# A change to a kernel

A Trainium2 kernel in raw Bass. Each change is traced through the code before it is run; then its result is given, and at the end why.

## The inputs

From the reference program:

~~~python
D_MODEL = 1024
BATCH = 1
SEQ = 256
DEPTH = 2
GRID_W = 64
CTX_LEN = 256
N_MIXERS = 2
N_HYENA = (DEPTH + N_MIXERS - 1) // N_MIXERS
N_MLSTM = DEPTH // N_MIXERS
N_SUB = 3
N_MOD = 3 * N_SUB
D_FF = 2816
NORM_EPS = 1e-6
POS_BASE = 10000.0
HY_ORDER = 2
HY_SHORT = 3
HY_EMB = 33
HY_BANDS = (HY_EMB - 1) // 2
HY_FILT_HIDDEN = 64
HY_DECAY_SLOW = -math.log(1e-2) / 1.5
HY_DECAY_FAST = -math.log(1e-2) / 0.3
ML_INNER = 2 * D_MODEL
ML_HEADS = 4
ML_HEAD_DIM = ML_INNER // ML_HEADS
ML_QKV_BLOCK = 4
ML_CONV = 3
ML_CHUNK = 64
ML_NORM_EPS = 1e-5
ML_FGATE_BIAS_LO = 3.0
ML_FGATE_BIAS_HI = 6.0
kernel_name = 'hyena_mlstm_macaron_dit'
~~~

The reference program's inputs, by name, type and shape:

~~~text
x: float32 [1, 256, 1024]
c: float32 [1, 1024]
ctx: float32 [1, 256, 1024]
c_ctx: float32 [1024]
ada_w: float32 [2, 1024, 9216]
ada_b: float32 [2, 9216]
norm_g: float32 [2, 3, 1024]
final_g: float32 [1024]
ffn_w_in: float32 [2, 2, 1024, 5632]
ffn_w_out: float32 [2, 2, 2816, 1024]
hy_w_in: float32 [1, 1024, 3072]
hy_b_in: float32 [1, 3072]
hy_conv_w: float32 [1, 3, 3072]
hy_conv_b: float32 [1, 3072]
hy_f_w1: float32 [1, 33, 64]
hy_f_b1: float32 [1, 64]
hy_f_w2: float32 [1, 64, 64]
hy_f_b2: float32 [1, 64]
hy_f_w3: float32 [1, 64, 4096]
hy_f_b3: float32 [1, 4096]
hy_f_freq: float32 [1, 2, 64]
hy_log_decay: float32 [1, 2, 2, 1024]
hy_skip: float32 [1, 2, 1024]
hy_w_out: float32 [1, 1024, 1024]
hy_b_out: float32 [1, 1024]
ml_w_up: float32 [1, 1024, 4096]
ml_conv_w: float32 [1, 3, 2048]
ml_conv_b: float32 [1, 2048]
ml_w_q: float32 [1, 512, 4, 4]
ml_w_k: float32 [1, 512, 4, 4]
ml_w_v: float32 [1, 512, 4, 4]
ml_w_gate: float32 [1, 6144, 16]
ml_b_gate: float32 [1, 16]
ml_norm_g: float32 [1, 2048]
ml_skip: float32 [1, 2048]
ml_w_down: float32 [1, 2048, 1024]
~~~

## The kernel

This version passes the check below. Parts that the changes do not touch are left out, as marked.

~~~python
import math
from contextlib import ExitStack
import numpy as np
import concourse.bass as bass
from concourse import mybir
F32 = mybir.dt.float32
F32R = mybir.dt.float32r
ALU = mybir.AluOpType
ACT = mybir.ActivationFunctionType
P = 128
D = 1024
KT = D // P
CTX = 256
LAT = 256
TOK = CTX + LAT
# ... lines 16 to 21 left out
INNER = 2 * D
HEADS = 4
DH = INNER // HEADS
HT = DH // P
IT = INNER // P
FILT = 64
# ... lines 28 to 34 left out
G_HYIN, G_HYOUT, G_MLUP, G_MLDN = 33, 45, 115, 131
# ... lines 36 to 46 left out
def build(nc, dram):
    at, n_vec = column_places()
    with ExitStack() as ctx:
# ... lines 50 to 57 left out
        def sem(name):
            return ctx.enter_context(nc.semaphore(name))
# ... lines 60 to 78 left out
        ident = fixed("ident", [P, P])
# ... lines 80 to 85 left out
        def col(name, i=0, n=1):
            return vec[:, at[name] + i:at[name] + i + n]
# ... lines 88 to 120 left out
        xs = over("xs", [P, IT, LAT], scr_at + 16384)
# ... lines 122 to 125 left out
        zs = over("zs", [P, IT, LAT], scr_at + 32768)
        row_i = over("row_i", [P, 2, TOK], tmp_at)
        row_f = over("row_f", [P, 2, TOK], tmp_at + 4096)
        row_c = over("row_c", [P, 2, TOK], ada_at)
# ... lines 130 to 136 left out
        ht = [over(f"ht{j}", [P, INNER], act_at + 8192 + 16384 * j) for j in range(2)]
        pt = over("pt", [P, 2, 4, P], act_at + 16384)
        pc = over("pc", [P, TOK], act_at + 20480)
        acols = over("acols", [P, 256], act_at + 22528)
        ym = over("ym", [P, IT, LAT], scr_at)
        out_sb = over("out_sb", [P, KT, LAT], scr_at)
        ps = ctx.enter_context(nc.psum_tensor("ps", [P, 8, 512], F32))
        s_const, s_tok, s_pos = sem("const_loaded"), sem("tokens_loaded"), sem("pos_loaded")
        s_mlp, s_w3, s_decay, s_fdft = sem("mlp_loaded"), sem("w3_loaded"), sem("decay_loaded"), sem("filter_dft_loaded")
        s_dft, s_bdt, s_mask, s_out = sem("dft_loaded"), sem("gate_w_loaded"), sem("mask_loaded"), sem("out_stored")
        w_loaded = [sem("w_loaded0"), sem("w_loaded1")]
        w_hi_done, w_lo_done, w_used = sem("w_hi_done"), sem("w_lo_done"), sem("w_used")
        ada_loaded = [sem("ada_loaded0"), sem("ada_loaded1")]
        ada_used, ada_evac, ada_cols, ada_mods = sem("ada_used"), sem("ada_evac"), sem("ada_cols"), sem("ada_mods")
        cond_zero, cond_ready = sem("cond_zero"), sem("cond_ready")
        h_ready, sq_ready, ss_done, std_ready = sem("h_ready"), sem("sq_ready"), sem("ss_done"), sem("std_ready")
        rstd_ready, diag_ready, rb_ready = sem("rstd_ready"), sem("diag_ready"), sem("rb_ready")
        tn_ready, uhi_ready, u_ready = sem("tn_ready"), sem("uhi_ready"), sem("u_ready")
        sq_added, in_free = sem("sq_added"), sem("in_free")
        coef_ready, silu_done, mul_done = sem("coef_ready"), sem("silu_done"), sem("mul_done")
        in_hi, in_lo, y_done = sem("in_hi"), sem("in_lo"), sem("y_done")
        f_pe, f_act, f_dve = sem("filter_pe"), sem("filter_act"), sem("filter_dve")
        pad_zero, pad_ready, conv_step = sem("pad_zero"), sem("pad_ready"), sem("conv_step")
        t_done, t_evac, fwd_done, fwd_evac = sem("t_done"), sem("t_evac"), sem("fwd_done"), sem("fwd_evac")
        pw_done, inv_done, z_done, hy_step = sem("pw_done"), sem("inv_done"), sem("z_done"), sem("hy_step")
        comb_step = sem("comb_step")
        masked = sem("masked")
        bd_loaded = [sem("bd_loaded0"), sem("bd_loaded1")]
        xm_ready, xc_step, xc_ready, xs_done = sem("xm_ready"), sem("xc_step"), sem("xc_ready"), sem("xs_done")
        kq_done, kq_evac, v_done, v_evac, qkv_done = (
            sem("kq_done"), sem("kq_evac"), sem("v_done"), sem("v_evac"), sem("qkv_done"))
        sc_done, sc_evac, z_evac = sem("sc_done"), sem("sc_evac"), sem("z_evac")
        sel_done, row_act, row_dve = sem("sel_done"), sem("row_act"), sem("row_dve")
        rcol_done, rcol_ready, bc_done, a_dve, a_exp = (
# ... lines 171 to 184 stand in the diff
        ACT_F = {s: i + 1 for i, s in enumerate(
            ["sin0", "sin1", "decay0", "window0"]
            + [f"{s}{u + (s in ('decay', 'window'))}" for u in range(4)
               for s in ("squares", "decay", "window", "re", "im", "sums") if u < 3 or s not in ("decay", "window")]
            + ["std"])}
        DVE_F = {s: i + 1 for i, s in enumerate(
            ["ones_row"] + [f"arg{g}_{k}" for g in range(2) for k in range(7)]
            + [f"{s}{u}" for u in range(4) for s in ("taps", "sum", "diff", "half", "all")] + ["rstd"])}
        A_STEPS = 9
        R = slice(0, HEADS)
        block = ctx.enter_context(nc.Block())
        @block.sync
        def _(sp):
# ... lines 198 to 203 left out
            def load_pairs(g, n):
                with sp.Fori(0, n) as i:
# ... lines 206 to 213 left out
            sp.dma_start(ident[:], dram["ident"]).then_inc(s_const, 16)
# ... lines 215 to 248 left out
            sp.wait_ge(out_ready, KT)
# ... lines 250 to 252 left out
        def _(pool):
# ... lines 254 to 262 left out
            pool.wait_ge(row_dve, ROW["g"])
            for it in range(8):
                hd, jt = it // 2, it % 2
                pool.wait_ge(sc_evac, hd + 1)
                pool.tensor_tensor(score_b[:, hd, jt], score[:, hd, jt, LATC], mask[:, 1, jt], ALU.mult).then_inc(masked, 1)
                pool.wait_ge(masked, 2 * it + 1)
                pool.tensor_tensor(score[:, hd, jt, LATC], score[:, hd, jt, LATC], mask[:, 0, jt],
                                   ALU.mult).then_inc(masked, 1)
        @block.scalar
        def _(act):
            def split_w(g, i=0):
                if g >= N_BLOCKS:
                    return
                act.wait_ge(w_loaded[g % 2], 16 * (g // 2 + 1) + 16 * i)
                if g >= 2:
                    act.wait_ge(w_used, g - 1 + 2 * i)
                act.activation(w_hi[:, g % 2, :], w_raw[:, g % 2, :], ACT.Copy).then_inc(w_hi_done, 1)
            def squares(n, cols):
                act.activation(col("warm"), col("one"), ACT.Sqrt)
                for m in range(KT):
# ... lines 283 to 288 left out
                act.activation(cols4[:, 0, 0:w], ps[:, 0, 0:w], ACT.Sqrt, bias=col("eps_norm")).then_inc(std_ready, 1)
            def affine(n, cols):
                act.wait_ge(ada_mods, ADA_PAIRS * n + 2)
                for k in range(KT):
                    act.wait_ge(tn_ready, 8 * n + k + 1)
                    for c, cd in SEQS:
                        if c.start >= cols.start:
                            last = act.activation(act_hi[:, k, c], tn[:, k % 4, c], ACT.Identity,
                                                  bias=mods[:, 24 * n + k, cd:cd + 1])
                    last.then_inc(uhi_ready, 1)
            def ffn_in(f, cols, first_out):
                g0 = G_FFN[f]
                def step(p, i=0):
# ... lines 302 to 305 left out
                    split_w(g0 + 2 * p + 2, i)
                    if p == NFI - 1:
                        first_out()
                    split_w(g0 + 2 * p + 3, i)
                step(0)
                with act.Fori(0, NFI - 2) as i:
                    step(1, i)
                step(NFI - 1)
            def out_proj(o, cols, src, first_ready):
                g0, nb = OUT_BLOCKS[o], OUT_N[o]
                def split_in(b, i=0):
                    if b < 2:
# ... lines 318 to 323 stand in the diff
                    split_w(g0 + b + 2, i)
                    if b + 2 < nb:
                        split_in(b + 2, i)
                def first():
# ... lines 328 to 334 stand in the diff
                            step(1, i)
                    for b in range(2 * loops, nb - 1):
                        step(b)
                return first, rest
            act.wait_ge(s_mlp, 32)
            act.wait_ge(cond_zero, 1)
            act.activation(cond_pad[:, :, 0:2], col("cond", 0, 16).rearrange("p (k c) -> p k c", c=2),
# ... lines 342 to 345 left out
            def windows(u):
# ... lines 347 to 349 left out
                act.activation(e, e, ACT.Exp).then_inc(f_act, 1)
# ... lines 351 to 353 left out
                for dr in range(2):
                    for t in range(2):
                        last = act.activation(window[:, dr, t], e[:, dr], ACT.Exp, scale=col("neg_t", t))
# ... lines 357 to 376 left out
            act.activation(rnorm[:], rnorm[:], ACT.Sqrt, bias=col("eps_filt")).then_inc(f_act, 1)
# ... lines 378 to 389 left out
            def hy_in(j, i=0):
                for t in range(2):
# ... lines 392 to 398 left out
                    act.activation(pad[:, t, :, 1:257],
                                   ps[:, 2 * (j % 2) + t, :].rearrange("p (s n) -> p s n", s=2), ACT.Identity,
                                   bias=vec[:, bass.ds(at["hy_b_in"] + tile + 4 * i, 1)]).then_inc(pad_ready, 1)
# ... lines 402 to 422 left out
            split_w(G_FFN[1] + 1)
            ffn(1, 2, ALLC)
            affine(3, ALLC)
            split_w(G_FFN[2] + 1)
            ffn(2, 3, ALLC)
            affine(4, ALLC)
            split_w(G_MLUP + 1)
            for j in range(8):
                for t in range(2):
# ... lines 432 to 434 left out
                    if t == 0:
                        act.wait_ge(w_used, G_MLUP + j + 1)
# ... lines 437 to 441 left out
                split_w(G_MLUP + j + 2)
# ... lines 443 to 445 left out
                for t in range(2):
                    tile = 2 * j + t
                    act.wait_ge(kq_done, tile + 1)
                    act.activation(q_head[:, tile % HT, :], ps[:, 5, 0:LAT], ACT.Copy)
                    act.activation(k_head[:, tile % HT, :], ps[:, 4, :], ACT.Copy).then_inc(kq_evac, 1)
# ... lines 451 to 472 stand in the diff
                z_step(3, i)
            act.wait_ge(row_dve, ROW["m"])
            act.activation(row_c[R], row_d[R], ACT.Exp, scale=-1.0).then_inc(row_act, 1)
            act.wait_ge(rcol_done, 1)
            act.activation(acols[:, 0:16], ps[:, 6, 0:16], ACT.Copy, scale=-1.0)
            act.activation(acols[:, 16:32], ps[:, 6, 16:32], ACT.Copy).then_inc(rcol_ready, 1)
            act.wait_ge(rcol_ready, 1)
            def weights(it):
                hd, jt = it // 2, it % 2
# ... lines 482 to 484 left out
                for dr in range(2):
                    c = (dr * 2 + jt) * HEADS + hd
                    act.activation(pd[it % 2][:, dr, :], ps[:, 4 - 2 * (hd % 2) + dr, :], ACT.Exp,
                                   bias=acols[:, c:c + 1]).then_inc(a_exp, 1)
            def values(it):
# ... lines 490 to 495 stand in the diff
                    values(it - 2)
                if it < 7:
                    weights(it + 1)
                act.wait_ge(pt_done, it + 1)
                if it >= 2:
# ... lines 501 to 513 stand in the diff
            affine(5, LATC)
            split_w(G_FFN[3] + 1)
            ffn(3, 5, LATC)
        @block.vector
        def _(dve):
            def split_w(g, i=0):
                if g >= N_BLOCKS:
                    return
                dve.wait_ge(w_hi_done, g + 1 + 2 * i)
                dve.tensor_tensor(w_lo[:, g % 2, :], w_raw[:, g % 2, :], w_hi[:, g % 2, :].bitcast(F32),
                                  ALU.subtract).then_inc(w_lo_done, 1)
# ... lines 525 to 529 left out
            def ada_bias(q):
                dve.wait_ge(ada_cols, q + 1)
                b = vec[:, bass.ds(at["ada_b"] + 4 * q, 4)].rearrange("p (a b) -> p a b", b=1)
                dve.tensor_tensor(mods[:, bass.ds(4 * q, 4), :], ps[:, 5, 0:8].rearrange("p (a b) -> p a b", b=2),
                                  b.to_broadcast([P, 4, 2]), ALU.add).then_inc(ada_mods, 1)
            def coefs(n):
                dve.wait_ge(ada_mods, ADA_PAIRS * (n + 1))
                g = col("norm_g", 8 * n, 8).rearrange("p (a b) -> p a b", b=1).to_broadcast([P, KT, 2])
                dve.scalar_tensor_tensor(coef_a[:, n], mods[:, 24 * n + 8:24 * n + 16, :], 1.0, g,
                                         ALU.add, ALU.mult).then_inc(coef_ready, 1)
                dve.tensor_scalar(coef_g[:, n], mods[:, 24 * n + 16:24 * n + 24, :], 1.0 if n % 3 == 1 else 0.5,
                                  None, ALU.mult).then_inc(coef_ready, 1)
            def norm(n, cols, final=False, pair=None):
                w = (cols.stop - cols.start) // P
                if n > 0:
                    split_w(NORM_BLOCKS[n])
                dve.wait_ge(std_ready, n + 1)
                dve.reciprocal(cols4[:, 1, 0:w], cols4[:, 0, 0:w]).then_inc(rstd_ready, 1)
                dve.wait_ge(rstd_ready, n + 1)
                for t in range(w):
                    last = dve.tensor_scalar(diag[:, t, :], ident[:], cols4[:, 1, t:t + 1], None, ALU.mult)
# ... lines 551 to 562 left out
                for k in range(KT):
                    if final:
                        dve.scalar_tensor_tensor(out_sb[:, k, :], h[:, k, cols], col("final_g", k), ps[:, 6, cols],
                                                 ALU.mult, ALU.mult).then_inc(out_ready, 1)
# ... lines 567 to 581 left out
            def add_squares(n, m, cols):
# ... lines 583 to 585 left out
                dve.tensor_tensor(sq_sum[:, cols], sq[:, 0, cols] if m == 1 else sq_sum[:, cols],
                                  sq[:, m % 2, cols], ALU.add).then_inc(sq_added, 1)
            def ffn_in(f, cols, first_out, q0=0, n_ada=0):
                g0 = G_FFN[f]
                def step(p, i=0, ada=False):
# ... lines 591 to 597 left out
                    dve.tensor_tensor(hidden[:, bass.ds(2 * p + 2 * i, 2), cols], silu_g[:, :, cols],
                                      ps[:, 2:4, cols], ALU.mult).then_inc(mul_done, 1)
                    split_w(g0 + 2 * p + 3, i)
# ... lines 601 to 603 left out
                if n_ada > 1:
                    with dve.Fori(0, n_ada - 1) as i:
                        step(1, i, True)
                first = max(n_ada, 1)
                if first < NFI - 1:
                    with dve.Fori(0, NFI - 1 - first) as i:
                        step(first, i)
                step(NFI - 1)
            def out_proj(o, cols):
                g0, nb = OUT_BLOCKS[o], OUT_N[o]
                def split_in(b, src, i=0):
                    dve.wait_ge(in_hi, IN_BEFORE[o] + b + 1 + 2 * i)
                    s = 2 * (b % 2)
                    dve.tensor_tensor(act_lo[:, s:s + 2, cols], src(b, i), act_hi[:, s:s + 2, cols].bitcast(F32),
                                      ALU.subtract).then_inc(in_lo, 1)
                if o == 1:
                    src = lambda b, i: hyp[:, 2 * b:2 * b + 2, :]
                elif o == 4:
                    src = lambda b, i: ym[:, bass.ds(2 * b + 4 * i, 2), :]
                else:
                    src = lambda b, i: hidden[:, bass.ds(2 * b + 4 * i, 2), cols]
                def step(b, i=0):
                    split_w(g0 + b + 2, i)
                    if b + 2 < nb:
                        split_in(b + 2, src, i)
                def first():
                    split_in(0, src)
                    split_in(1, src)
# ... lines 632 to 638 stand in the diff
                            step(1, i)
                    for b in range(2 * loops, nb - 2):
                        step(b)
                    dve.wait_ge(coef_ready, 2 * o + 2)
                    for m in range(KT):
                        dve.wait_ge(y_done, 8 * o + m + 1)
                        for c, cd in SEQS:
                            if c.start >= cols.start:
                                last = dve.scalar_tensor_tensor(h[:, m, c], ps[:, m, c], coef_g[:, o, m, cd:cd + 1],
                                                                h[:, m, c], ALU.mult, ALU.add)
# ... lines 649 to 651 left out
                    add_squares(o + 1, KT - 1, cols)
# ... lines 653 to 667 left out
            for stage in range(2):
                n = DVE_F[f"arg{stage}_0"] - 1
                dve.wait_ge(f_pe, PE_F[f"mlp{stage}"])
                bias = col("f_b1" if stage == 0 else "f_b2")[0:FILT]
                dve.tensor_scalar(X, ps[0:FILT, 2, 0:256], bias, col("f_freq", stage)[0:FILT],
                                  ALU.add, ALU.mult).then_inc(f_dve, 1)
                dve.wait_ge(f_dve, n + 1)
                dve.tensor_scalar(N, X, 1.0 / two_pi, magic, ALU.mult, ALU.add).then_inc(f_dve, 1)
                dve.wait_ge(f_dve, n + 2)
                dve.tensor_scalar(N, N, magic, None, ALU.subtract).then_inc(f_dve, 1)
                dve.wait_ge(f_dve, n + 3)
                dve.scalar_tensor_tensor(X, N, -c1, X, ALU.mult, ALU.add).then_inc(f_dve, 1)
                dve.wait_ge(f_dve, n + 4)
                dve.scalar_tensor_tensor(X, N, -c2, X, ALU.mult, ALU.add).then_inc(f_dve, 1)
                dve.wait_ge(f_dve, n + 5)
                dve.scalar_tensor_tensor(X, N, -c3, X, ALU.mult, ALU.add).then_inc(f_dve, 1)
# ... lines 684 to 688 left out
            for u in range(4):
# ... lines 690 to 701 left out
                dve.tensor_tensor(fsd[:, 0], fk[:, 0], fk[:, 1], ALU.add).then_inc(f_dve, 1)
                dve.tensor_tensor(fsd[:, 1], fk[:, 0], fk[:, 1], ALU.subtract).then_inc(f_dve, 1)
# ... lines 704 to 707 left out
                dve.tensor_tensor(fsq[:, 0], fsq[:, 0], fsq[:, 1], ALU.add).then_inc(f_dve, 1)
                dve.wait_ge(f_dve, DVE_F[f"half{u}"])
                dve.tensor_tensor(fsq[:, 0, 0], fsq[:, 0, 0], fsq[:, 0, 1], ALU.add).then_inc(f_dve, 1)
# ... lines 711 to 716 left out
                if u < 2:
                    for m in range(4 * u, 4 * u + 4):
                        dve.tensor_tensor(h[:, m, LATC], h[:, m, LATC], pos[:, m, :], ALU.add).then_inc(h_ready, 1)
# ... lines 720 to 724 left out
            dve.reciprocal(rnorm[:], rnorm[:]).then_inc(f_dve, 1)
# ... lines 726 to 731 left out
            def conv(dst, t, w0, wn, b0, tile, i, per, step_sem):
# ... lines 733 to 735 left out
                dve.tensor_scalar(dst, pad[:, t, :, 1:257], c(w0 + wn), c(b0), ALU.mult, ALU.add).then_inc(step_sem, 1)
                dve.wait_ge(step_sem, n + 1)
                dve.scalar_tensor_tensor(dst, pad[:, t, :, 0:256], c(w0), dst, ALU.mult, ALU.add).then_inc(step_sem, 1)
                dve.wait_ge(step_sem, n + 2)
                dve.scalar_tensor_tensor(dst, pad[:, t, :, 2:258], c(w0 + 2 * wn), dst,
                                         ALU.mult, ALU.add).then_inc(step_sem, 1)
# ... lines 742 to 766 left out
            def pointwise(st):
# ... lines 768 to 783 left out
                dve.tensor_tensor(zi, zi, pwb[:], ALU.add).then_inc(pw_done, 1)
            def gate(st):
# ... lines 786 to 802 left out
                dve.tensor_tensor(v, gate_t[:], x, ALU.mult).then_inc(z_done, 1)
# ... lines 804 to 812 left out
            split_w(G_FFN[1] + 1)
            ffn(1, 2, ALLC, q0=20, n_ada=10)
            norm(3, ALLC, pair=30)
            split_w(G_FFN[2] + 1)
            dve.wait_ge(s_bdt, 64)
            for kind in range(3):
                w = w4[:, kind].rearrange("p t (j a) -> p t j a", a=1).to_broadcast([P, IT, 4, 16])
                ins = dve.tensor_tensor(wg4[:, kind], wg4[:, kind], w, ALU.mult)
            ins.then_inc(comb_step, 1)
            dve.wait_ge(comb_step, 1)
            for kind in range(3):
                ins = dve.tensor_tensor(wg4[:, kind, :, 0:2], wg4[:, kind, :, 0:2], wg4[:, kind, :, 2:4], ALU.add)
            ins.then_inc(comb_step, 1)
            dve.wait_ge(comb_step, 2)
            for kind in range(3):
                ins = dve.tensor_tensor(wg4[:, kind, :, 0], wg4[:, kind, :, 0], wg4[:, kind, :, 1], ALU.add)
            ins.then_inc(comb_step, 1)
            dve.wait_ge(comb_step, 3)
            dve.tensor_tensor(w_comb[:, :, 0], wg4[:, 0, :, 0], wg4[:, 1, :, 0], ALU.add)
# ... lines 832 to 834 left out
            split_w(G_MLUP + 1)
            dve.memset(pad[:], 0.0).then_inc(pad_zero, 1)
            for j in range(8):
# ... lines 838 to 844 left out
                    conv(dst, t, at["ml_conv_w"], 16, at["ml_conv_b"], tile, 0, 0, xc_step)
                split_w(G_MLUP + j + 2)
                for t in range(2):
                    tile = 2 * j + t
                    dve.wait_ge(xc_ready, tile + 1)
# ... lines 850 to 868 stand in the diff
                for dr in range(2):
                    for part, c in enumerate((slice(0, CTX), slice(CTX, TOK))):
                        def view(x):
                            return x[:, ::-1] if dr else x
                        if part == 0:
                            init = 0.0
                        else:
                            init = out[R, dr, CTX - 1:CTX] if dr == 0 else out[R, dr, 0:1]
                            dve.wait_ge(row_dve, ROW[steps_of[2 * dr]])
                        s = view(src[R, dr, c])
                        dve.tensor_tensor_scan(view(out[R, dr, c]), s, zeros if second is None else s, init,
                                               op, op).then_inc(row_dve, 1)
# ... lines 881 to 892 stand in the diff
            def stats(it):
                dve.wait_ge(pv_evac, it + 1)
                hv = ht[it % 2][:, it // 2 * DH:(it // 2 + 1) * DH]
# ... lines 896 to 901 stand in the diff
                qn = acols[:, 32 + 2 * it:34 + 2 * it]
                qn_b = acols[:, 168 + it:169 + it]
                rd = acols[:, 48 + 2 * it:50 + 2 * it]
                p = pd[it % 2]
                dve.wait_ge(masked, 2 * it + 2)
                dve.wait_ge(a_exp, 2 * it + 1)
                dve.scalar_tensor_tensor(p[:, 0, :], p[:, 0, :], 1.0, score[:, hd, jt, :], ALU.min, ALU.mult,
                                         accum_out=qn[:, 0:1]).then_inc(a_dve, 1)
                dve.wait_ge(a_exp, 2 * it + 2)
                dve.scalar_tensor_tensor(p[:, 1, 0:CTX], p[:, 1, 0:CTX], 1.0, score[:, hd, jt, 0:CTX], ALU.min, ALU.mult,
                                         accum_out=qn[:, 1:2]).then_inc(a_dve, 1)
                dve.scalar_tensor_tensor(p[:, 1, LATC], p[:, 1, LATC], 1.0, score_b[:, hd, jt], ALU.min, ALU.mult,
                                         accum_out=qn_b).then_inc(a_dve, 1)
                dve.wait_ge(a_dve, n + 3)
                dve.tensor_tensor(qn[:, 1:2], qn[:, 1:2], qn_b, ALU.add).then_inc(a_dve, 1)
                dve.wait_ge(a_dve, n + 4)
                dve.scalar_tensor_tensor(rd, qn, -1.0, qn, ALU.mult, ALU.max).then_inc(a_dve, 1)
                dve.wait_ge(a_dve, n + 5)
                dve.tensor_tensor(rd, rd, rc[:, 1, :, jt, hd], ALU.max).then_inc(a_dve, 1)
                dve.wait_ge(a_dve, n + 6)
                dve.reciprocal(rd, rd).then_inc(a_dve, 1)
                dve.wait_ge(a_dve, n + 7)
                if it > 0:
                    dve.wait_ge(pt_done, it)
# ... lines 926 to 950 stand in the diff
            norm(5, LATC)
            split_w(G_FFN[3] + 1)
            ffn(3, 5, LATC)
            norm(6, LATC, final=True)
        @block.tensor
        def _(pe):
# ... lines 957 to 961 left out
            def in_block(g, i, bank, cols, norm_n=None, frees=False):
# ... lines 963 to 966 left out
                for k in range(KT):
                    if norm_n is not None:
                        pe.wait_ge(u_ready, 8 * norm_n + k + 1)
                    for t in range(2):
                        c = slice(t * P, t * P + P)
                        mm = product(ps[:, bank + t, cols], (wh[:, k, c], wl[:, k, c]),
                                     (act_hi[:, k, cols], act_lo[:, k, cols]), k == 0, k == KT - 1)
# ... lines 974 to 997 left out
            def square_sums(n, cols, block_done=False):
                pe.wait_ge(sq_added, 7 * n + KT - 1)
# ... lines 1000 to 1019 left out
            def ffn_in(f, n, cols, q0=0, n_ada=0, turned=None):
                g0 = G_FFN[f]
                def step(p, i=0, ada=False):
# ... lines 1023 to 1025 left out
                    if p == 0 and turned is not None:
# ... lines 1027 to 1035 left out
                if n_ada > 1:
                    with pe.Fori(0, n_ada - 1) as i:
                        step(1, i, True)
                first = max(n_ada, 1)
                if first < NFI - 1:
                    with pe.Fori(0, NFI - 1 - first) as i:
                        step(first, i)
                step(NFI - 1)
            def out_proj(o, cols, pairs, pair=None):
                g0, nb = OUT_BLOCKS[o], OUT_N[o]
# ... lines 1046 to 1051 left out
                    wl = w_lo[:, sw, :].rearrange("p (k c) -> p k c", c=D)
                    return lambda k, m: ((wh[:, k, m * P:m * P + P], wl[:, k, m * P:m * P + P]),
                                         (act_hi[:, 2 * s + k, cols], act_lo[:, 2 * s + k, cols]))
                def step(b, i=0):
                    pe.wait_ge(w_lo_done, g0 + b + 1 + 2 * i)
# ... lines 1057 to 1070 stand in the diff
                        step(2, i)
                for b in range(1 + 2 * loops, nb - 1):
                    step(b)
                b = nb - 1
                pe.wait_ge(w_lo_done, g0 + b + 1)
                pe.wait_ge(in_lo, IN_BEFORE[o] + b + 1)
                ops = operands(b)
                for m in range(KT):
# ... lines 1079 to 1202 left out
            def qkv(j):
                for t in range(2):
# ... lines 1205 to 1223 left out
                    pe.matmul(ps[0:16, 7, :], w_comb[:, tile, 0, :], xc[:, t, :], start=tile == 0, stop=tile == IT - 1,
                              skip_group_check=True)
                    pe.matmul(ps[32:48, 7, :], w_comb[:, tile, 1, :], pad[:, t, :, 1:257], start=tile == 0,
                              stop=tile == IT - 1, skip_group_check=True).then_inc(qkv_done, 1)
            up(0)
            for j in range(8):
                up(j + 1)
                qkv(j)
                if j % 2:
                    hd = j // 2
                    pe.wait_ge(kq_evac, HT * (hd + 1))
                    for jt in range(2):
                        for k in range(HT):
                            mm = pe.matmul(ps[:, 4 + jt, :], q_head[:, k, jt * P:jt * P + P], k_head[:, k, :],
                                           start=k == 0, stop=k == HT - 1)
                    mm.then_inc(sc_done, 1)
            up(9)
            pe.wait_ge(row_dve, ROW["gsum1"])
            pe.wait_ge(sc_evac, HEADS)
            pe.wait_ge(v_evac, IT)
            for g in range(2):
                if g == 1:
                    pe.wait_ge(sel_done, 1)
                for r in range(4):
                    a = slice(32 * g, 32 * g + 16)
                    mm = pe.matmul(ps[R, 4 + r, :], ident[a, 32 * g + 4 * r:32 * g + 4 * r + 4], gsum[a, :],
                                   start=g == 0, stop=g == 1)
                mm.then_inc(sel_done, 1)
            def z_block(j, i):
                pe.wait_ge(z_evac, j - 1 + 2 * i)
                in_block(G_MLUP + 8 + j, i, 2 * (j % 2), LATC)
# ... lines 1255 to 1261 stand in the diff
                        o0 = ((q * 2 + dr) * 2 + jt) * HEADS
                        mm = pe.transpose(ps[:, 6, o0:o0 + HEADS], rows[R, dr, CTX + jt * P:CTX + jt * P + P],
                                          ident[R, 0:HEADS])
            mm.then_inc(rcol_done, 1)
            pe.wait_ge(z_evac, 8)
            def spread(hd):
                if hd >= 2:
                    pe.wait_ge(a_exp, 4 * (hd - 1))
                for dr in range(2):
                    mm = pe.matmul(ps[:, 4 - 2 * (hd % 2) + dr, :], ident[R, hd:hd + 1].to_broadcast([HEADS, P]),
                                   row_g[R, dr, :], start=True, stop=True)
                mm.then_inc(bc_done, 1)
            def turn_p(it):
                pe.wait_ge(a_dve, A_STEPS * (it + 1))
                if it >= 2:
                    pe.wait_ge(pt_evac, it - 1)
                elif it == 0:
                    pe.wait_ge(rcol_ready, 1)
# ... lines 1280 to 1285 stand in the diff
            for it in range(8):
                hd = it // 2
                if it < 7:
# ... lines 1289 to 1294 stand in the diff
                for q in range(4):
# ... lines 1296 to 1308 stand in the diff
def constants():
    f = np.float32
    n = CTX
    t = np.arange(n, dtype=f)
    t_norm = (t / f(n - 1)).astype(f)
# ... lines 1314 to 1329 left out
    return {"t_norm": t_norm, "feats": feats, "dft_f": fwd.astype(f), "dft_i": inv.astype(f),
            "pos": emb.astype(f).T.reshape(KT, P, LAT).transpose(1, 0, 2), "mask": mask}
def lay_out(x, c, ctx, c_ctx, ada_w, ada_b, norm_g, final_g, ffn_w_in, ffn_w_out, hy_w_in, hy_b_in, hy_conv_w,
            hy_conv_b, hy_f_w1, hy_f_b1, hy_f_w2, hy_f_b2, hy_f_w3, hy_f_b3, hy_f_freq, hy_log_decay, hy_skip,
            hy_w_out, hy_b_out, ml_w_up, ml_conv_w, ml_conv_b, ml_w_q, ml_w_k, ml_w_v, ml_w_gate, ml_b_gate,
            ml_norm_g, ml_skip, ml_w_down):
# ... lines 1336 to 1338 left out
    def in_blocks(w):
        return w.reshape(KT, P, -1, 256).transpose(2, 1, 0, 3).reshape(-1, P, BLK)
    def out_blocks(w):
        return w.reshape(-1, 2, P, D).transpose(0, 2, 1, 3).reshape(-1, P, BLK)
    def ffn_blocks(layer, half):
        w = in_blocks(ffn_w_in[layer, half])
        pairs = np.stack([w[:NFI], w[NFI:]], axis=1).reshape(2 * NFI, P, BLK)
        return [pairs, out_blocks(ffn_w_out[layer, half])]
# ... lines 1347 to 1423 left out
~~~

## The check

Each version is built for the chip and then run in the instruction-level simulator with its race detector on. The run must end, and the outputs must be finite and agree with the reference within bounds. A version can fail by a data race, a semaphore race, a deadlock, NaN or inf, wrong values, a read of memory that it has not written, or a refusal by the build. The simulator fills memory that was never written with NaN and refuses most reads of bytes that still belong to an earlier tile.

## Change 1, to the kernel above

~~~diff
--- before.py
+++ after.py
@@ -171,14 +171,15 @@
             sem("rcol_done"), sem("rcol_ready"), sem("bc_done"), sem("a_dve"), sem("a_exp"))
         pt_done, pt_evac, pv_done, pv_evac, stat_done = (
             sem("pt_done"), sem("pt_evac"), sem("pv_done"), sem("pv_evac"), sem("stat_done"))
-        hn_std, hn_ready, hnt_done, ym_step = sem("hn_std"), sem("hn_ready"), sem("hnt_done"), sem("ym_step")
+        hn_std, hn_ready, hnt_done, ym_step, ym_ready = (
+            sem("hn_std"), sem("hn_ready"), sem("hnt_done"), sem("ym_step"), sem("ym_ready"))
         out_ready = sem("out_ready")
         IN_BEFORE = [0, 11, 15, 26, 37, 45]
         OUT_BLOCKS = [G_FFN[0] + 22, G_HYOUT, G_FFN[1] + 22, G_FFN[2] + 22, G_MLDN, G_FFN[3] + 22]
         OUT_N = [NFO, 4, NFO, NFO, 8, NFO]
         NORM_BLOCKS = [0] + [g + n for g, n in zip(OUT_BLOCKS, OUT_N)]
         ROW = {s: i + 1 for i, s in enumerate(
-            ("zero", "gsum0", "gsum1", "i0", "f0", "i1", "f1", "lf", "cum0", "cum1", "cum2", "cum3", "g",
+            ("zero", "gsum0", "gsum1", "i0", "f0", "i1", "f1", "abs", "lf", "cum0", "cum1", "cum2", "cum3", "g",
              "max0", "max1", "max2", "max3", "m"))}
         PE_F = {s: i + 1 for i, s in enumerate(
             ["mlp0", "mlp1"] + [f"{s}{u}" for u in range(4) for s in ("taps", "re", "im", "sums")])}
@@ -318,6 +319,8 @@
                         first_ready(act, b)
                     else:
                         act.wait_ge(w_used, g0 + b - 1 + 2 * i)
+                        if o == 4:
+                            act.wait_ge(ym_ready, b // 2 + 1)
                     s = 2 * (b % 2)
                     act.activation(act_hi[:, s:s + 2, cols], src(b, i), ACT.Copy).then_inc(in_hi, 1)
                 def step(b, i=0):
@@ -328,7 +331,7 @@
                     split_in(0)
                     split_in(1)
                 def rest():
-                    loops = (nb - 3) // 2
+                    loops = 0 if o == 4 else (nb - 3) // 2
                     if loops:
                         with act.Fori(0, loops) as i:
                             step(0, i)
@@ -451,22 +454,23 @@
                     act.wait_ge(v_done, tile + 1)
                     act.activation(v_tok[:, :, tile * P:tile * P + P],
                                    ps[:, 6, :].rearrange("p (a c) -> p a c", a=4), ACT.Copy).then_inc(v_evac, 1)
+                if j == 7:
+                    split_w(G_MLUP + 10)
                 if j % 2:
                     act.wait_ge(sc_done, j // 2 + 1)
                     act.activation(score[:, j // 2], ps[:, 4:6, :], ACT.Copy, scale=DH ** -0.5).then_inc(sc_evac, 1)
             act.wait_ge(xs_done, IT)
-            def z_step(j, i=0):
+            def z_step(j, i=0, split=True):
                 act.wait_ge(w_used, G_MLUP + 9 + j + 2 * i)
                 act.activation(zs[:, bass.ds(2 * j + 4 * i, 2), :], ps[:, 2 * (j % 2):2 * (j % 2) + 2, LATC],
                                ACT.Silu).then_inc(z_evac, 1)
-                split_w(G_MLUP + 10 + j, i)
-            z_step(0)
+                if split:
+                    split_w(G_MLUP + 10 + j, i)
+            z_step(0, split=False)
             z_step(1)
-            act.wait_ge(row_dve, ROW["f1"])
-            act.activation(row_c[R], row_f[R], ACT.Abs).then_inc(row_act, 1)
+            act.wait_ge(row_dve, ROW["abs"])
+            act.activation(row_c[R], row_c[R], ACT.Exp, scale=-1.0).then_inc(row_act, 1)
             act.wait_ge(row_act, 1)
-            act.activation(row_c[R], row_c[R], ACT.Exp, scale=-1.0).then_inc(row_act, 1)
-            act.wait_ge(row_act, 2)
             act.activation(row_c[R], row_c[R], ACT.Ln, bias=col("one")[R]).then_inc(row_act, 1)
             with act.Fori(0, 3) as i:
                 z_step(2, i)
@@ -490,6 +494,11 @@
                 act.wait_ge(pv_done, it + 1)
                 act.activation(ht[it % 2][:, it // 2 * DH:(it // 2 + 1) * DH], ps[:, 7 - 7 * (it % 2), :],
                                ACT.Copy).then_inc(pv_evac, 1)
+            def deviation(g):
+                act.wait_ge(stat_done, 8 * (g + 1))
+                act.activation(acols[:, 152 + 4 * g:156 + 4 * g],
+                               acols[:, 64 + 8 * g:72 + 8 * g].rearrange("p (a b) -> p a b", b=2)[:, :, 1],
+                               ACT.Sqrt, bias=col("eps_ml")).then_inc(hn_std, 1)
             weights(0)
             for it in range(8):
                 if it >= 2:
@@ -501,13 +510,13 @@
                     act.wait_ge(pv_done, it - 1)
                 act.activation(pt[:, it % 2], ps[:, 6 - 5 * (it % 2), :].rearrange("p (a c) -> p a c", a=4),
                                ACT.Copy).then_inc(pt_evac, 1)
+                if it == 6:
+                    deviation(0)
             values(6)
             values(7)
-            act.wait_ge(stat_done, 16)
-            act.activation(acols[:, 152:160], acols[:, 64:80].rearrange("p (a b) -> p a b", b=2)[:, :, 1],
-                           ACT.Sqrt, bias=col("eps_ml")).then_inc(hn_std, 1)
+            deviation(1)
             first, rest = out_proj(4, LATC, lambda b, i: ym[:, bass.ds(2 * b + 4 * i, 2), :],
-                                   lambda e, b: e.wait_ge(ym_step, 2 * IT))
+                                   lambda e, b: e.wait_ge(ym_ready, 1))
             first()
             rest()
             squares(5, LATC)
@@ -632,7 +641,7 @@
                 def rest():
                     if o < 5:
                         coefs(o + 1)
-                    loops = (nb - 3) // 2
+                    loops = 0 if o == 4 else (nb - 3) // 2
                     if loops:
                         with dve.Fori(0, loops) as i:
                             step(0, i)
@@ -850,19 +859,21 @@
                     dve.tensor_scalar(xs[:, tile, :], xc[:, t, LATC], col("ml_skip", tile), None,
                                       ALU.mult).then_inc(xs_done, 1)
             split_w(G_MLUP + 10)
-            split_w(G_MLUP + 11)
             dve.wait_ge(qkv_done, IT)
             dve.memset(cond_pad[:], 0.0).then_inc(row_dve, 1)
             zeros = cond_pad[R].rearrange("p k c -> p (k c)")
             for g in range(2):
                 dve.tensor_copy(gsum[32 * g:32 * g + 16, :], ps[32 * g:32 * g + 16, 7, :]).then_inc(row_dve, 1)
+            split_w(G_MLUP + 11)
             dve.wait_ge(sel_done, 2)
             for dr in range(2):
                 dve.tensor_scalar(row_i[R, dr], ps[R, 4 + 2 * dr, :], col("b_gate", 2 * dr)[R], None,
                                   ALU.add).then_inc(row_dve, 1)
                 dve.tensor_scalar(row_f[R, dr], ps[R, 5 + 2 * dr, :], col("b_gate", 2 * dr + 1)[R], None,
                                   ALU.add).then_inc(row_dve, 1)
-            dve.wait_ge(row_act, 3)
+            dve.wait_ge(row_dve, ROW["f1"])
+            dve.scalar_tensor_tensor(row_c[R], row_f[R], -1.0, row_f[R], ALU.mult, ALU.max).then_inc(row_dve, 1)
+            dve.wait_ge(row_act, 2)
             dve.scalar_tensor_tensor(row_f[R], row_f[R], 0.0, row_c[R], ALU.min, ALU.subtract).then_inc(row_dve, 1)
             def scans(out, src, second, op, steps_of):
                 dve.wait_ge(row_dve, ROW[steps_of[0]] - 1)
@@ -881,12 +892,14 @@
             scans(row_d, row_f, None, ALU.add, ("cum0", "cum1", "cum2", "cum3"))
             dve.wait_ge(row_dve, ROW["cum3"])
             dve.tensor_tensor(row_g[R], row_i[R], row_d[R], ALU.subtract).then_inc(row_dve, 1)
+            split_w(G_MLUP + 12)
             scans(row_e, row_g, True, ALU.max, ("max0", "max1", "max2", "max3"))
             dve.wait_ge(row_dve, ROW["max3"])
             dve.tensor_tensor(row_d[R], row_d[R], row_e[R], ALU.add).then_inc(row_dve, 1)
-            with dve.Fori(0, 3) as i:
-                split_w(G_MLUP + 12, i)
-                split_w(G_MLUP + 13, i)
+            split_w(G_MLUP + 13)
+            with dve.Fori(0, 2) as i:
+                split_w(G_MLUP + 14, i)
+                split_w(G_MLUP + 15, i)
             dve.wait_ge(rcol_ready, 1)
             dve.wait_ge(sc_evac, HEADS)
             rc = acols[:, 0:32].rearrange("p (q d j e) -> p q d j e", q=2, d=2, j=2)
@@ -896,6 +909,24 @@
                 dve.bn_stats(acols[:, 104 + 6 * it:110 + 6 * it], hv).then_inc(stat_done, 1)
                 dve.wait_ge(stat_done, 2 * it + 1)
                 dve.bn_aggr(acols[:, 64 + 2 * it:66 + 2 * it], acols[:, 104 + 6 * it:110 + 6 * it]).then_inc(stat_done, 1)
+            def normalize(g):
+                dve.wait_ge(hn_std, g + 1)
+                dve.reciprocal(acols[:, 160 + 4 * g:164 + 4 * g], acols[:, 152 + 4 * g:156 + 4 * g]).then_inc(hn_ready, 1)
+                dve.wait_ge(hn_ready, 5 * g + 1)
+                for it in range(4 * g, 4 * g + 4):
+                    hv = ht[it % 2][:, it // 2 * DH:(it // 2 + 1) * DH]
+                    dve.tensor_scalar(hv, hv, acols[:, 64 + 2 * it:65 + 2 * it], acols[:, 160 + it:161 + it],
+                                      ALU.subtract, ALU.mult).then_inc(hn_ready, 1)
+            def gate_heads(g):
+                dve.wait_ge(z_evac, 8)
+                for half in range(2):
+                    c0 = 8 * g + 4 * half
+                    for ct in range(c0, c0 + 4):
+                        dve.wait_ge(hnt_done, ct + 1)
+                        dve.scalar_tensor_tensor(ym[:, ct, :], ps[:, 2 + ct // 2 % 4, ct % 2 * 256:ct % 2 * 256 + 256],
+                                                 col("ml_norm_g", ct), xs[:, ct, :], ALU.mult, ALU.add).then_inc(ym_step, 1)
+                    dve.wait_ge(ym_step, c0 + 4)
+                    dve.tensor_tensor(ym[:, c0:c0 + 4], ym[:, c0:c0 + 4], zs[:, c0:c0 + 4], ALU.mult).then_inc(ym_ready, 1)
             for it in range(8):
                 hd, jt = it // 2, it % 2
                 n = A_STEPS * it
@@ -926,25 +957,15 @@
                 dve.tensor_scalar(pc[:], p[:, 0, :], rd[:, 0:1], None, ALU.mult).then_inc(a_dve, 1)
                 dve.wait_ge(a_dve, n + 8)
                 dve.scalar_tensor_tensor(pc[:], p[:, 1, :], rd[:, 1:2], pc[:], ALU.mult, ALU.add).then_inc(a_dve, 1)
+                if it == 7:
+                    normalize(0)
                 if it >= 2:
                     stats(it - 2)
             stats(6)
+            gate_heads(0)
             stats(7)
-            dve.wait_ge(hn_std, 1)
-            dve.reciprocal(acols[:, 160:168], acols[:, 152:160]).then_inc(hn_ready, 1)
-            dve.wait_ge(hn_ready, 1)
-            dve.wait_ge(pv_evac, 8)
-            for it in range(8):
-                hv = ht[it % 2][:, it // 2 * DH:(it // 2 + 1) * DH]
-                dve.tensor_scalar(hv, hv, acols[:, 64 + 2 * it:65 + 2 * it], acols[:, 160 + it:161 + it],
-                                  ALU.subtract, ALU.mult).then_inc(hn_ready, 1)
-            dve.wait_ge(z_evac, 8)
-            for ct in range(IT):
-                dve.wait_ge(hnt_done, ct + 1)
-                dve.scalar_tensor_tensor(ym[:, ct, :], ps[:, 6 + ct % 2, 0:256], col("ml_norm_g", ct), xs[:, ct, :],
-                                         ALU.mult, ALU.add).then_inc(ym_step, 1)
-                dve.wait_ge(ym_step, 2 * ct + 1)
-                dve.tensor_tensor(ym[:, ct, :], ym[:, ct, :], zs[:, ct, :], ALU.mult).then_inc(ym_step, 1)
+            normalize(1)
+            gate_heads(1)
             first, rest = out_proj(4, LATC)
             first()
             rest()
@@ -1057,14 +1078,17 @@
                     pe.wait_ge(in_lo, IN_BEFORE[o] + b + 1 + 2 * i)
                     ops = operands(b)
                     for k in range(2):
-                        for m in ((4, 5, 6, 7, 0, 1, 2, 3) if f is not None else range(KT)):
+                        for m in ((6, 7, 0, 1, 2, 3, 4, 5) if o == 4 else
+                                  (4, 5, 6, 7, 0, 1, 2, 3) if f is not None else range(KT)):
+                            if o == 4 and b == 0 and k == 0 and m >= 2:
+                                pe.wait_ge(pv_evac, 8) if m > 5 else pe.wait_ge(ym_step, min(2 * m + 6, 16))
                             if f is not None and isinstance(b, int) and b == 0 and k == 0 and m == 0:
                                 pe.wait_ge(mul_done, NFI * (f + 1))
                             w, x = ops(k, m)
                             mm = product(ps[:, m, cols], w, x, b == 0 and k == 0, False)
                     mm.then_inc(w_used, 1)
                 step(0)
-                loops = (nb - 3) // 2
+                loops = 0 if o == 4 else (nb - 3) // 2
                 if loops:
                     with pe.Fori(0, loops) as i:
                         step(1, i)
@@ -1255,7 +1279,7 @@
             with pe.Fori(0, 3) as i:
                 z_block(2, i)
                 z_block(3, i)
-            pe.wait_ge(row_act, 4)
+            pe.wait_ge(row_act, 3)
             for q, rows in enumerate((row_e, row_c)):
                 for dr in range(2):
                     for jt in range(2):
@@ -1280,6 +1304,16 @@
                 for q in range(4):
                     mm = pe.transpose(ps[:, 6 - 5 * (it % 2), q * P:q * P + P], pc[:, q * P:q * P + P], ident[:])
                 mm.then_inc(pt_done, 1)
+            def turn_h(g):
+                pe.wait_ge(a_exp, 16)
+                for ct in range(8 * g, 8 * g + 8):
+                    pe.wait_ge(hn_ready, 5 * g + 3 + 2 * (ct // HT % 2))
+                    if g == 1:
+                        pe.wait_ge(ym_step, 2 * (ct // 2) - 6)
+                    for jt in range(2):
+                        mm = pe.transpose(ps[:, 2 + ct // 2 % 4, ct % 2 * 256 + jt * P:ct % 2 * 256 + jt * P + P],
+                                          ht[jt][:, ct * P:ct * P + P], ident[:])
+                    mm.then_inc(hnt_done, 1)
             spread(0)
             spread(1)
             turn_p(0)
@@ -1289,6 +1323,8 @@
                     turn_p(it + 1)
                 if it % 2 and hd < 2:
                     spread(hd + 2)
+                if it == 7:
+                    turn_h(0)
                 pe.wait_ge(pt_evac, it + 1)
                 if it >= 2:
                     pe.wait_ge(pv_evac, it - 1)
@@ -1296,13 +1332,7 @@
                     mm = pe.matmul(ps[:, 7 - 7 * (it % 2), :], pt[:, it % 2, q, :], v_tok[:, q, hd * DH:(hd + 1) * DH],
                                    start=q == 0, stop=q == 3)
                 mm.then_inc(pv_done, 1)
-            for ct in range(IT):
-                pe.wait_ge(hn_ready, 3 + 2 * (ct // HT))
-                if ct >= 2:
-                    pe.wait_ge(ym_step, 2 * (ct - 2) + 1)
-                for jt in range(2):
-                    mm = pe.transpose(ps[:, 6 + ct % 2, jt * P:jt * P + P], ht[jt][:, ct * P:ct * P + P], ident[:])
-                mm.then_inc(hnt_done, 1)
+            turn_h(1)
             out_proj(4, LATC, 0)
             ffn_in(3, 5, LATC)
             out_proj(5, LATC, 0)
~~~

### Trace

1. Hunks in order.
   - New semaphore `ym_ready`. `ROW` gains "abs" at 8, so "lf" is 9.
   - ACT `out_proj`: `ym_ready` waits for o == 4, and `loops` becomes 0.
   - ACT: `split_w(G_MLUP + 10)` moves to j == 7, and `z_step(0)` loses its split. Abs moves to DVE, so `row_act` ends at 3.
   - ACT: `deviation(g)` replaces one Sqrt over acols 152:160, and `first_ready` waits `ym_ready` 1.
   - DVE: `loops` becomes 0, and splits +11, +12 and +13 move.
   - DVE: `normalize(g)` and `gate_heads(g)` are new, and `gate_heads(g)` uses banks 2 to 5, two `ct` per bank. `ym_step` is one per `ct`, and `ym_ready` is one per four.
   - PE: new bank order and waits in `out_proj(4)`, `row_act` 3, and `turn_h(g)` on banks 2 to 5, with `turn_h(0)` before PV(7).

2. Gate rows. DVE increments run zero 1, gsum 2 and 3, i0..f1 4 to 7, abs 8, lf 9. `dve.wait_ge(row_dve, ROW["f1"])` precedes the read of `row_f`, and (-f) max f is |f|. ACT waits 8, Exp gives `row_act` 1, Ln waits 1 and gives 2, DVE waits 2. The later Exp gives 3, which PE awaits. `scans` waits on `ROW[...] - 1` by name, so it shifts too. Values and counts agree.

3. Could a moved split deadlock? ACT +10 waits `w_used` G_MLUP+9, which is block +8. PE issues it as `up(8)` before `qkv(7)`, and its low half was split at j = 6. DVE +11 needs ACT's `z_step(1)`, hence block +9 from `up(9)`, whose split was made at j = 7. The gsum copies come before DVE +11, so PE reaches the selection matmuls. DVE +12 needs block +10 used, in `z_block(2)`, with +10 already split; +13 needs +11. "m" is incremented before +13. The remaining splits are 14, 15, 16, 17: two plus four makes the former six. No cycle appears.

4. Statistics. acols 64+8g..72+8g hold mean and variance for it = 4g..4g+3, and Sqrt goes to 152+4g..156+4g. `deviation(0)` waits `stat_done` 8, which is stats(0..3); stats(3) runs at DVE it = 5. ACT calls it at it = 6, after `pt_evac` 7. DVE at it = 7 needs `a_exp` 16 (ACT `weights(7)`, issued earlier in ACT it = 6) and `pt_done` 7, then `hn_std` 1. `normalize(0)` brings `hn_ready` to 5; `normalize(1)` waits 6 and ends at 10. For `normalize(1)`, the dropped `pv_evac` 8 wait is supplied by `stats(7)`.

5. Does `turn_h(0)` before PV(7) close a loop? It needs `a_exp` 16 and `hn_ready` 5. Neither depends on PV(7), since DVE at it = 7 reaches `normalize(0)` before `stats(5)`. `gate_heads(0)` follows `stats(6)` (PV(6), issued earlier), and `stats(7)` gets PV(7) after `turn_h(0)`. For g = 0, ct 0..3 wait 3 and ct 4..7 wait 5; for g = 1 the waits are 8 and 10. Each matches two `it` per head. The order is live.

6. Banks against older users. `spread` wrote 4,5 / 2,3 / 4,5 / 2,3, and `a_exp` 16 covers all of ACT's reads. PV uses 7 and 0, and `turn_p` uses 6 and 1. For g = 1, ct = 8 waits `ym_step` 2 (ct 0 and 1 read from bank 2), ct = 10 waits 4, ct = 14 waits 8. Reuse between the groups is ordered for the whole bank.

7. Within a bank: can PE write the second half while DVE reads the first? ct = 8 goes to `ps[:, 2, 0:256]` and ct = 9 to `ps[:, 2, 256:512]`. Each ends in its own `mm.then_inc(hnt_done, 1)`. DVE reads ct = 8 after `dve.wait_ge(hnt_done, ct + 1)`, that is 9, which says nothing of ct = 9. PE's ct = 9 waits `hn_ready` 8 and `ym_step` 2, both already met when ct = 8 was issued; neither waits for DVE's read of ct = 8. So the transposes of ct = 9 and the read of ct = 8 are unordered, in one bank and on the same four quadrants. The Trainium skill's PSUM page says that a TensorE write and a VectorE read collide per bank and quadrant even at disjoint columns, and asks for guards by bank.

8. Other pairs. For g = 0, ct 0/1, 2/3, 4/5 and 6/7 have the same gap. DVE usually arrives late there, after stats(5) and stats(6), but `pv_evac` 7 covers PV(6), which PE issued before `turn_h(0)`, so nothing orders it. For g = 1, `gate_heads(1)` follows `normalize(1)` directly. PE may start ct = 8 after the second normalization, and ct = 12 only after the fourth, so the streams run close together. The removed code put consecutive `ct` in banks 6 and 7 and waited before reusing one, so it never had this pairing.

9. Output projection. `ym_ready` counts 1..4 for ct 0..3, 4..7, 8..11, 12..15. Blocks 0 and 1 need 1, block 2 needs 2, block 7 needs 4; `b // 2 + 1` gives these. On PE, banks 6, 7, 0 follow `pv_evac` 8, and banks 2..5 wait `ym_step` 10, 12, 14, 16, the last reader of each. With loops 0, PE does block 0, 1..6 and 7; ACT steps 0..6 and DVE 0..5, with DVE's last split left to `norm`. `act_lo` over pt and pc is written only after `stats(7)`, hence after PV(7).

10. `ym` at `scr_at` is now written while PV(7) may read `v_tok`. The placement of `v_tok` is left out, so nothing is concluded there.

11. Counts, values and liveness hold. The one fault found is the unordered access to banks 2 to 5 between PE's odd `ct` transpose and DVE's read of the even `ct`. It touches no common bytes, so a detector that orders only bytes, or sees overlap only in time, could let it through. The forecast is a PSUM bank conflict reported as a data race, first possible in `gate_heads(0)` and most likely in `gate_heads(1)`.

Verdict before the run: it fails with a data race (chance of passing: 39 in 100).

### Result

The version failed with a data race.

~~~text
PsumBankConflict: PSUM bank conflict (core 0): DVE READ(ps) and the earlier PE WRITE(ps) both use PSUM bank 2, partitions 0-31, and nothing orders them: the earlier instruction is PE instruction #7315 and engine DVE is only synchronized with PE instructions through #7313.
Prior Instruction I-8193 :  PE Matmult out=[dt.float32@ps_set+1408:[[4096, 128], [1, 128]]] in=[dt.float32@ident_61_set:[[128, 128], [1, 128]], dt.float32@ht1_115_set+128:[[2048, 128], [1, 128]]] start_tensor_calc=True stop_tensor_calc=True is_transpose=True tile_size=(128, 128) tile_position=(0, 0)  update:S[hnt_done]++1
Current Instruction I-3706 : DVE TensorScalarPtr wait:S[hnt_done]>=1 out=[dt.float32@ym_119_set:[[4096, 128], [1, 256]]] in=[dt.float32@ps_set+1024:[[4096, 128], [1, 256]], dt.float32@vec_57_set+264:[[476, 128], [1, 1]], dt.float32@xs_97_set:[[4096, 128], [1, 256]]] op0=AluOpType.mult reverse0=False op1=AluOpType.add reverse1=False apply_transpose=False is_tensor_scalar_addr=False is_scalar_tensor_tensor=True is_tensor_tensor_scan=False negate_second_output=False  update:S[ym_step]++1
~~~

## Trying a fix

Steps 7 and 8 found it: bank 2, PE #7315 writes offset 1408, the odd `ct` 1, while DVE reads offset 1024, `ct` 0, after `S[hnt_done]>=1`, synchronized only through #7313. The read must wait for both tiles of its bank, in both groups.

~~~diff
--- before.py
+++ after.py
@@ -923,5 +923,5 @@
                     c0 = 8 * g + 4 * half
                     for ct in range(c0, c0 + 4):
-                        dve.wait_ge(hnt_done, ct + 1)
+                        dve.wait_ge(hnt_done, ct + 2 - ct % 2)
                         dve.scalar_tensor_tensor(ym[:, ct, :], ps[:, 2 + ct // 2 % 4, ct % 2 * 256:ct % 2 * 256 + 256],
                                                  col("ml_norm_g", ct), xs[:, ct, :], ALU.mult, ALU.add).then_inc(ym_step, 1)
~~~

The waits become 2, 2, 4, 4 up to 16, 16, so both tiles of a bank are written before either is read. PE already waits for both group 0 reads before reusing a bank, and the odd tile needs nothing more than the even one, so no cycle arises. The remaining risk is a hidden fault: `ym` at `scr_at` is written before `pv_evac` 8, over storage whose other users are left out. Chance of passing: 83 in 100.

The patched version passed the check.

The run confirms that the patched version passes the check, with `ym` still written before `stats(7)`; it was not run on a chip. The patch cures the fault: each read waits for the last write to its bank. What it gives up is only the overlap of an even tile's read with its neighbour's transposes, which was the fault itself. The forecast's risk over `scr_at` rested on left-out placements and did not show. No other printed place needs the same mend.

## Why change 1 failed

The rule that decides the case is the Trainium skill's PSUM page's: a TensorE write and a VectorE read in one bank and quadrant collide even at disjoint columns, so guards go by bank. Before the change, consecutive `ct` alternated between banks 6 and 7, and PE waited for the read of `ct - 2` before reusing a bank.

That page measures error 1004 and wrong read data on trn2, so on a chip the run could end with that error and wrong values whenever the two overlap in time. This kernel on a chip: not run.

The trace in hindsight. The forecast was right, and for the real cause. Step 7 decided it, and step 8 extended it to ct 0/1, which is the reported pair. Step 11's worry about a detector "that orders only bytes" is settled: the check goes by bank and partitions. "Most likely in `gate_heads(1)`" was a guess about timing; the report came at the first pair of `gate_heads(0)`. Step 10 rested on the left-out placement of `v_tok`, and the pass of the patched version, with no change there, settles it for the simulator. The same pass supports the liveness and count results of steps 2 to 6 and 9.

To carry over. When a change packs two tiles that PE writes with separate increments into the same quadrants of one PSUM bank, check that the read of the first tile is ordered against the write of the second. Either the reader waits for the second tile's increment, as in the patch, or PE waits for the read before it writes the second tile.
